# A change to a kernel

A Trainium2 kernel in Tile. Each change is traced through the code before it is run; then its result is given, and at the end why.

## The inputs

From the reference program:

~~~python
D_MODEL = 1024
BATCH = 1
SEQ = 1024
DEPTH = 1
N_MEM = 256
EPS = 1e-6
S5_WIDTH = D_MODEL // 2
S5_GROUP = 16
S5_GROUPS = S5_WIDTH // S5_GROUP
S5_STATE = 64
DT_MIN = 1e-3
DT_MAX = 1e-1
M_WIDTH = D_MODEL // 2
M_HEADS = 4
M_HEAD_DIM = M_WIDTH // M_HEADS
M_CONV = 4
M_CHUNK = 128
X_HEADS = 4
X_HEAD_DIM = D_MODEL // X_HEADS
D_FF = ((8 * D_MODEL // 3 + 255) // 256) * 256
FFN_CONV = 3
IN_WIDTHS = (S5_WIDTH, M_WIDTH, M_WIDTH, M_WIDTH, M_WIDTH, M_HEADS, M_HEADS, 2 * D_MODEL)
IN_WIDTH = sum(IN_WIDTHS)
kernel_name = "hybrid_s5_mlstm_gated_xattn_convffn"
~~~

The reference program's inputs, by name, type and shape:

~~~text
x: float32 [1, 1024, 1024]
mem: float32 [1, 256, 1024]
mix_norm_g: float32 [1, 1024]
w_in: float32 [1, 1024, 4616]
s5_lam_re: float32 [1, 32, 64]
s5_lam_im: float32 [1, 32, 64]
s5_b_re: float32 [1, 32, 64, 16]
s5_b_im: float32 [1, 32, 64, 16]
s5_c_re: float32 [1, 32, 16, 64]
s5_c_im: float32 [1, 32, 16, 64]
s5_d: float32 [1, 32, 16]
s5_log_dt: float32 [1, 32]
s5_w_glu: float32 [1, 512, 512]
s5_b_glu: float32 [1, 512]
m_conv_w: float32 [1, 4, 1024]
m_conv_b: float32 [1, 1024]
m_b_i: float32 [1, 4]
m_b_f: float32 [1, 4]
m_norm_g: float32 [1, 512]
w_br_s5: float32 [1, 512, 1024]
w_br_m: float32 [1, 512, 1024]
b_gate: float32 [1, 2048]
w_out: float32 [1, 1024, 1024]
x_norm_g: float32 [1, 1024]
mem_norm_g: float32 [1, 1024]
x_wq: float32 [1, 1024, 1024]
x_wkv: float32 [1, 1024, 2048]
x_wo: float32 [1, 1024, 1024]
f_norm_g: float32 [1, 1024]
f_w_up: float32 [1, 1024, 5632]
f_conv_w: float32 [1, 3, 5632]
f_conv_b: float32 [1, 5632]
f_w_down: float32 [1, 2816, 1024]
final_norm_g: float32 [1024]
~~~

## The kernel

This version passes the check below. Parts that the changes do not touch are left out, as marked.

~~~python
from contextlib import ExitStack
import math
import concourse.bass as bass
import concourse.tile as tile
from concourse import mybir
from concourse._compat import with_exitstack
from concourse.masks import make_identity
F32 = mybir.dt.float32
F32R = mybir.dt.float32r
I32 = mybir.dt.int32
AF = mybir.ActivationFunctionType
ALU = mybir.AluOpType
AX = mybir.AxisListType
PSUM = bass.MemoryType.PSUM
DRAM = bass.MemoryType.DRAM
P = 128
T = 1024
D = 1024
KD = D // P
NCH = T // P
EPS = 1e-6
MAGIC = 12582912.0
# ... lines 23 to 26 left out
DFF = 2816
NF = DFF // P
NH = 4
GROUPS = 32
CHG = 16
STATES = 64
BLK = 8
NBLK = T // BLK
PAIRS = GROUPS // 2
QP = 4
NS = 34
NX = 10
COLS = {}
# ... lines 40 to 47 left out
NCOLS = _at
def _f32r(v):
    import numpy as np
    b = np.float32(v).view(np.uint32).astype(np.int64)
    b = (b + 0x800) & ~0xFFF
    return float(np.uint32(b).view(np.float32))
# ... lines 54 to 57 left out
def hybrid_layer(ctx: ExitStack, tc: tile.TileContext, a, dbg=None):
    nc = tc.nc
    cp = ctx.enter_context(tc.tile_pool(name="cp", bufs=1))
    sp = ctx.enter_context(tc.tile_pool(name="sp", bufs=1))
    wp = ctx.enter_context(tc.tile_pool(name="wp", bufs=2))
    sm = ctx.enter_context(tc.tile_pool(name="sm", bufs=1))
    pm = ctx.enter_context(tc.tile_pool(name="pm", bufs=1, space=PSUM))
    dr = ctx.enter_context(tc.tile_pool(name="dr", bufs=1, space=DRAM))
    seq = [0]
    def nm(s):
        seq[0] += 1
        return f"{s}_{seq[0]}"
    def S(dt=F32, shape=(P, T)):
        return sp.tile(list(shape), dt, tag="S", bufs=NS, name=nm("S"))
    def X(dt=F32, shape=(P, T)):
        return sp.tile(list(shape), dt, tag="X", bufs=NX, name=nm("X"))
    def psM():
        return pm.tile([P, T], F32, tag="M", bufs=2, name=nm("M"))
    def psA():
        return pm.tile([P, 512], F32, tag="A", bufs=4, name=nm("A"))
    def small(shape, tag, bufs=1, dt=F32):
        return sm.tile(list(shape), dt, tag=tag, bufs=bufs, name=nm(tag))
    def dump(name, t, idx=None):
        if dbg is not None and name in dbg:
            d = dbg[name] if idx is None else dbg[name][idx]
            nc.sync.dma_start(out=d, in_=t)
    V, A, G, PE = nc.vector, nc.scalar, nc.gpsimd, nc.tensor
    cols = cp.tile([P, NCOLS], F32, name="cols")
    A.dma_start(out=cols, in_=a["cols"])
    def col(name, i=0, n=1):
        o, _ = COLS[name]
        return cols[:, o + i : o + i + n]
    ident = cp.tile([P, P], F32, name="ident")
    make_identity(nc, ident)
    ones = cp.tile([P, 1], F32, name="ones")
    G.memset(ones, 1.0)
    mask = cp.tile([P, P], F32, name="mask")
# ... lines 95 to 97 left out
    ctab = cp.tile([P, NBLK], F32, name="ctab")
    G.iota(ctab, pattern=[[1, NBLK]], base=0, channel_multiplier=0,
           allow_small_or_imprecise_dtypes=True)
    halfpi = cp.tile([P, 1], F32, name="halfpi")
    V.memset(halfpi, math.pi / 2)
    mhalf = cp.tile([P, 8], F32, name="mhalf")
    V.memset(mhalf, -0.5)
    def split(hi, lo, src, lo_eng=None):
        A.copy(out=hi, in_=src)
        (lo_eng or V).tensor_tensor(out=lo, in0=src, in1=hi.bitcast(F32), op=ALU.subtract)
    wcount = [0]
    def load_w(src, shape):
        fw = shape[0] * shape[1]
        raw = wp.tile([P, T], F32, tag="WR", name=nm("WR"))[:, :fw]
        nc.sync.dma_start(out=raw.rearrange("p (k n) -> p k n", k=shape[0]), in_=src)
        hi = wp.tile([P, T], F32R, tag="WH", name=nm("WH"))[:, :fw]
        lo = wp.tile([P, T], F32R, tag="WL", name=nm("WL"))[:, :fw]
        wcount[0] += 1
        split(hi, lo, raw, G if wcount[0] % 2 else V)
        return (hi.rearrange("p (k n) -> p k n", k=shape[0]),
                lo.rearrange("p (k n) -> p k n", k=shape[0]))
    def gemm_part(ps, wk, xh, xl, width, first, last):
        wh, wl = wk
        spans = [(s, min(s + 512, width)) for s in range(0, width, 512)]
        for lhsT, rhs, is_first, is_last in ((wh, xh, True, False), (wh, xl, False, False), (wl, xh, False, True)):
            for s, e in spans:
                PE.matmul(ps[:, s:e], lhsT, rhs[:, s:e], start=first and is_first, stop=last and is_last)
    def ntile(src, xs, nk=KD, width=T):
        wh, wl = load_w(src, (nk, P))
        ps = psM()
        for k in range(nk):
            gemm_part(ps, (wh[:, k, :], wl[:, k, :]), xs[k][0], xs[k][1], width, k == 0, k == nk - 1)
        return ps
    def rstd_col(sq, n, out):
        ps = psA()
        ntt = out.shape[1]
        for j in range(ntt):
            PE.matmul(ps[:, j : j + 1], sq[:, j * P : (j + 1) * P], ones[:, 0:1], start=True, stop=True)
        t = small([P, 8], "ms", 2)
        V.tensor_scalar(out=t[:, :ntt], in0=ps[:, :ntt], scalar1=1.0 / n, scalar2=EPS, op0=ALU.mult, op1=ALU.add)
        G.tensor_tensor(out=out, in0=t[:, :ntt], in1=mhalf[:, :ntt], op=ALU.pow)
    def bcast_col(cvec, halves):
        for i, ps in enumerate(halves):
            for j in range(4):
                PE.matmul(ps[:, j * P : (j + 1) * P], cvec[:, 4 * i + j : 4 * i + j + 1].broadcast_to([P, P]),
                          ident, start=True, stop=True)
    def rstd_bc(rcol, out):
        h = [psA(), psA()]
        bcast_col(rcol, h)
        for i in range(2):
            A.copy(out=out[:, 512 * i : 512 * i + 512], in_=h[i])
    def sq_acc(acc, x, first):
        if first:
            A.activation(out=acc, in_=x, func=AF.Square)
        else:
            t = X()
            A.activation(out=t, in_=x, func=AF.Square)
            V.tensor_tensor(out=acc, in0=acc, in1=t, op=ALU.add)
    def scaled_split(x, g, lo_eng=None):
        hi, lo = S(F32R), S(F32R)
        A.activation(out=hi, in_=x, func=AF.Copy, scale=g)
        V.scalar_tensor_tensor(out=lo, in0=x, scalar=g, in1=hi.bitcast(F32), op0=ALU.mult, op1=ALU.subtract)
        return hi, lo
    hx = []
    sqs = X()
    for k in range(KD):
        xr = X()
        nc.sync.dma_start(out=xr, in_=a["xT"][k])
        hx.append(scaled_split(xr, col("mix_g", k)))
        sq_acc(sqs, xr, k == 0)
    r1 = cp.tile([P, 8], F32, name="r1")
    rstd_col(sqs, D, r1)
    rb = S()
    rstd_bc(r1, rb)
    u_tiles = []
    Ud = dr.tile([512, BLK, NBLK], F32, name="Ud")
    Kd = dr.tile([GROUPS, CHG, 7 * CHG + P], F32, name="Kd")
    for j in range(4):
        ps = ntile(a["w_in"][j], hx)
        u = S()
        V.tensor_tensor(out=u.rearrange("p (s c) -> p c s", s=BLK), in0=ps.rearrange("p (c s) -> p c s", s=BLK),
                        in1=rb.rearrange("p (c s) -> p c s", s=BLK), op=ALU.mult)
        nc.sync.dma_start(out=Ud[j * P : (j + 1) * P].rearrange("p s c -> p (s c)"), in_=u)
        u_tiles.append(u)
        dump("u", u, j)
    n16 = 2 * PAIRS
    def sv(i, tile_, w=PAIRS):
        return tile_[:, i * PAIRS : i * PAIRS + w]
    def acc_exp(dst, x, w, tmp):
        n, r, p_, s_, ib = tmp
        V.tensor_scalar(out=x, in0=x, scalar1=-104.0, scalar2=89.0, op0=ALU.max, op1=ALU.min)
        V.tensor_scalar(out=n, in0=x, scalar1=LOG2E, scalar2=MAGIC, op0=ALU.mult, op1=ALU.add)
        V.tensor_scalar_add(n, n, -MAGIC)
        V.scalar_tensor_tensor(out=r, in0=n, scalar=-LN2_HI, in1=x, op0=ALU.mult, op1=ALU.add)
        V.scalar_tensor_tensor(out=r, in0=n, scalar=-LN2_LO, in1=r, op0=ALU.mult, op1=ALU.add)
        V.tensor_scalar_mul(p_, r, 1.0 / 5040)
        for c in (1.0 / 720, 1.0 / 120, 1.0 / 24, 1.0 / 6, 0.5, 1.0):
            V.scalar_tensor_tensor(out=p_, in0=p_, scalar=c, in1=r, op0=ALU.add, op1=ALU.mult)
        V.tensor_scalar_add(p_, p_, 1.0)
        V.tensor_scalar(out=s_, in0=n, scalar1=0.5, scalar2=MAGIC, op0=ALU.mult, op1=ALU.add)
        V.tensor_scalar_add(s_, s_, -MAGIC)
        V.tensor_tensor(out=n, in0=n, in1=s_, op=ALU.subtract)
        V.tensor_scalar(out=ib, in0=n, scalar1=127.0, scalar2=8388608.0, op0=ALU.add, op1=ALU.mult)
        V.tensor_tensor(out=p_, in0=p_, in1=ib.bitcast(F32), op=ALU.mult)
        V.tensor_scalar(out=ib, in0=s_, scalar1=127.0, scalar2=8388608.0, op0=ALU.add, op1=ALU.mult)
        V.tensor_tensor(out=dst, in0=p_, in1=ib.bitcast(F32), op=ALU.mult)
    def frac(dst, src, tmp):
        V.tensor_scalar(out=tmp, in0=src, scalar1=MAGIC, scalar2=-MAGIC, op0=ALU.add, op1=ALU.add)
        V.tensor_tensor(out=dst, in0=src, in1=tmp, op=ALU.subtract)
    def sincos(cos_out, sin_out, f, t1, t2, t3):
        A.activation(out=t1, in_=f, func=AF.Sin, scale=math.pi)
        A.activation(out=t2, in_=f, func=AF.Abs)
        A.activation(out=t2, in_=t2, func=AF.Sin, scale=-math.pi, bias=halfpi)
        V.scalar_tensor_tensor(out=sin_out, in0=t1, scalar=2.0, in1=t2, op0=ALU.mult, op1=ALU.mult)
        V.tensor_tensor(out=t3, in0=t1, in1=t1, op=ALU.mult)
        V.tensor_scalar(out=cos_out, in0=t3, scalar1=-2.0, scalar2=1.0, op0=ALU.mult, op1=ALU.add)
    BC = S()
    A.dma_start(out=BC, in_=a["s5_bc"])
    bcv = BC.rearrange("p (x q h) -> p x q h", x=4, q=PAIRS)
    tau_hi = small([P, PAIRS], "tau_hi")
    tau_lo = small([P, PAIRS], "tau_lo")
    rho = small([P, PAIRS], "rho")
    pw = S()[:, : 27 * PAIRS].rearrange("p (x j q) -> p x j q", x=3, j=9)
    tm = X()
    tmi = small([P, 2 * PAIRS], "tmi", 1, I32)
    lr, li = col("lam_re", 0, PAIRS), col("lam_im", 0, PAIRS)
    def tv(i, w=PAIRS):
        return tm[:, i * 2 * PAIRS : i * 2 * PAIRS + w]
    dt = tv(0)
    V.tensor_copy(out=tv(1), in_=col("log_dt", 0, PAIRS))
    acc_exp(dt, tv(1), PAIRS, (tv(2), tv(3), tv(4), tv(5), tmi[:, :PAIRS]))
    ex = tv(1, 2 * PAIRS)
    th = tv(6)
    V.tensor_tensor(out=ex[:, :PAIRS], in0=lr, in1=dt, op=ALU.mult)
    V.tensor_scalar_mul(ex[:, PAIRS:], ex[:, :PAIRS], float(BLK))
    V.tensor_tensor(out=th, in0=li, in1=dt, op=ALU.mult)
    mg = tv(7, 2 * PAIRS)
    acc_exp(mg, ex, 2 * PAIRS, (tv(2, 32), tv(3, 32), tv(4, 32), tv(5, 32), tmi))
    V.tensor_copy(out=rho, in_=mg[:, PAIRS:])
    thh = small([P, PAIRS], "thh", 1, F32R)
    V.tensor_copy(out=thh, in_=th)
    thf = thh.bitcast(F32)
    thl = tv(8)
    V.tensor_tensor(out=thl, in0=th, in1=thf, op=ALU.subtract)
# ... lines 242 to 250 left out
        V.tensor_tensor(out=fb, in0=fb, in1=fc, op=ALU.add)
        V.scalar_tensor_tensor(out=fb, in0=thf, scalar=TC3 * m, in1=fb, op0=ALU.mult, op1=ALU.add)
        V.scalar_tensor_tensor(out=fb, in0=thl, scalar=TC2 * m, in1=fb, op0=ALU.mult, op1=ALU.add)
# ... lines 254 to 266 left out
    V.tensor_tensor(out=pw[:, 0, 1, :], in0=mg[:, :PAIRS], in1=cs, op=ALU.mult)
    V.tensor_tensor(out=pw[:, 1, 1, :], in0=mg[:, :PAIRS], in1=sn, op=ALU.mult)
    def cmul(dr_, di_, ar, ai, br, bi, t1, t2, t3, t4, eng=None):
        e = eng or V
        e.tensor_tensor(out=t1, in0=ar, in1=br, op=ALU.mult)
        e.tensor_tensor(out=t2, in0=ai, in1=bi, op=ALU.mult)
        e.tensor_tensor(out=t3, in0=ar, in1=bi, op=ALU.mult)
        e.tensor_tensor(out=t4, in0=ai, in1=br, op=ALU.mult)
        e.tensor_tensor(out=dr_, in0=t1, in1=t2, op=ALU.subtract)
        e.tensor_tensor(out=di_, in0=t3, in1=t4, op=ALU.add)
# ... lines 277 to 288 left out
    V.tensor_tensor(out=c1, in0=lr, in1=lr, op=ALU.mult)
    V.tensor_tensor(out=c2, in0=li, in1=li, op=ALU.mult)
    V.tensor_tensor(out=c1, in0=c1, in1=c2, op=ALU.add)
    V.reciprocal(out=c1, in_=c1)
    V.tensor_tensor(out=c2, in0=am, in1=lr, op=ALU.mult)
    V.tensor_tensor(out=c3, in0=ai, in1=li, op=ALU.mult)
    V.tensor_tensor(out=c2, in0=c2, in1=c3, op=ALU.add)
    V.tensor_tensor(out=c2, in0=c2, in1=c1, op=ALU.mult)
    V.tensor_tensor(out=c3, in0=ai, in1=lr, op=ALU.mult)
    V.tensor_tensor(out=c4, in0=am, in1=li, op=ALU.mult)
    V.tensor_tensor(out=c3, in0=c3, in1=c4, op=ALU.subtract)
    V.tensor_tensor(out=c3, in0=c3, in1=c1, op=ALU.mult)
# ... lines 301 to 308 left out
    y_tiles = []
    def s5_quarter(qi):
# ... lines 311 to 314 left out
        tt = [t_[i // 2][:, (i % 2) * 512 : (i % 2) * 512 + 512] for i in range(4)]
        t4 = [t.rearrange("p (q j h) -> p q j h", q=QP, j=BLK) for t in tt]
        def bco(x, nj):
            return bcv[:, x, q0 : q0 + QP, :].unsqueeze(2).broadcast_to([P, QP, nj, CHG])
        def pwo(x, j0, nj):
            return pw[:, x, j0 : j0 + nj, q0 : q0 + QP].rearrange("p j q -> p q j").unsqueeze(3).broadcast_to([P, QP, nj, CHG])
# ... lines 321 to 346 left out
        A.copy(out=kk, in_=pk[0:32, :])
# ... lines 348 to 360 left out
        for j in range(BLK):
            nc.sync.dma_start(out=xgv[j * CHG : (j + 1) * CHG],
                              in_=Ud[qi * P : (qi + 1) * P, BLK - 1 - j, :].rearrange("(g h) c -> h g c", h=CHG))
            A.dma_start(out=dtv[j * CHG : (j + 1) * CHG],
                        in_=Kd[qi * 8 : qi * 8 + 8, :, j * CHG : j * CHG + P].rearrange("g h k -> h g k"))
        tb_ = X()
        Tr = tb_[:, :512].rearrange("p (q c) -> p q c", q=QP)
        Ti = tb_[:, 512:].rearrange("p (q c) -> p q c", q=QP)
        ta = [X(), X()]
        aa = [ta[i // 2][:, (i % 2) * 512 : (i % 2) * 512 + 512].rearrange("p (q c) -> p q c", q=QP) for i in range(4)]
        cb = ctab.unsqueeze(1).broadcast_to([P, QP, NBLK])
        V.tensor_tensor(out=aa[0], in0=cb, in1=tau_hi[:, q0 : q0 + QP].unsqueeze(2).broadcast_to([P, QP, NBLK]), op=ALU.mult)
        frac(aa[0], aa[0], aa[1])
        V.tensor_tensor(out=aa[1], in0=cb, in1=tau_lo[:, q0 : q0 + QP].unsqueeze(2).broadcast_to([P, QP, NBLK]), op=ALU.mult)
        V.tensor_tensor(out=aa[0], in0=aa[0], in1=aa[1], op=ALU.add)
        sincos(Tr, Ti, aa[0], aa[1], aa[2], aa[3])
        pf = [psA(), psA()]
        for q in range(QP):
            for x in range(2):
                for g in range(2):
                    PE.matmul(pf[x][64 * g : 64 * g + 64, q * P : (q + 1) * P], abtv[:, x, q, 64 * g : 64 * g + 64],
                              xgv[:, 2 * q + g, :], start=True, stop=True)
        pfv = [p.rearrange("p (q c) -> p q c", q=QP) for p in pf]
        gz = X()
# ... lines 385 to 388 left out
        V.tensor_tensor(out=cc[0], in0=Tr, in1=pfv[0], op=ALU.mult)
        V.tensor_tensor(out=cc[1], in0=Ti, in1=pfv[1], op=ALU.mult)
        V.tensor_tensor(out=cc[2], in0=Tr, in1=pfv[1], op=ALU.mult)
        V.tensor_tensor(out=cc[3], in0=Ti, in1=pfv[0], op=ALU.mult)
# ... lines 393 to 402 left out
        L = NBLK - 1
        V.tensor_tensor(out=cc[0], in0=Tr, in1=Gr, op=ALU.mult)
        G.tensor_tensor(out=cc[1], in0=Ti, in1=Gi, op=ALU.mult)
        V.tensor_tensor(out=cc[2], in0=Tr, in1=Gi, op=ALU.mult)
        G.tensor_tensor(out=cc[3], in0=Ti, in1=Gr, op=ALU.mult)
        V.tensor_tensor(out=Sr[:, :, 1:], in0=cc[0][:, :, :L], in1=cc[1][:, :, :L], op=ALU.subtract)
        V.tensor_tensor(out=Si[:, :, 1:], in0=cc[2][:, :, :L], in1=cc[3][:, :, :L], op=ALU.add)
        py = [psA(), psA()]
        for g in range(2):
            rows = slice(64 * g, 64 * g + 64)
            for q in range(QP):
                o = py[g][:, q * P : (q + 1) * P]
                PE.matmul(o, xgv[:, 2 * q + g, :], dtv[:, 2 * q + g, :], start=True, stop=False)
                PE.matmul(o, Sr[rows, q, :], carv[rows, q, 1:9, :].rearrange("p j h -> p (j h)"), start=False, stop=False)
                PE.matmul(o, Si[rows, q, :], caiv[rows, q, 1:9, :].rearrange("p j h -> p (j h)"), start=False, stop=True)
        yt = X()
        ytv = yt.rearrange("p (s q g h) -> p s q g h", s=BLK, q=QP, g=2)
        for g in range(2):
            A.copy(out=ytv[:, :, :, g, :].rearrange("p s q h -> p q s h"),
                   in_=py[g].rearrange("p (q s h) -> p q s h", q=QP, s=BLK))
        u = u_tiles[qi]
        for i in range(2):
            pt = psA()
            for s in range(4):
                PE.transpose(pt[:, s * P : (s + 1) * P], ytv[:, 4 * i + s].rearrange("p q g h -> p (q g h)"), ident)
            uh = u[:, 512 * i : 512 * i + 512]
            V.scalar_tensor_tensor(out=uh, in0=uh, scalar=col("s5_d", qi), in1=pt, op0=ALU.mult, op1=ALU.add)
        y = S()
        A.activation(out=y.rearrange("p (c s) -> p s c", s=BLK), in_=u.rearrange("p (s c) -> p s c", s=BLK),
                     func=AF.Gelu_apprx_tanh)
        y_tiles.append(y)
        dump("y0", y, qi)
    for qi in range(4):
        s5_quarter(qi)
    v_tiles = [S() for _ in range(4)]
    def vview(tt):
        return v_tiles[tt // 2][:, (tt % 2) * 512 : (tt % 2) * 512 + 512]
    wif = small([P, KD, 8], "wif")
    A.dma_start(out=wif, in_=a["w_if"])
    wifh = small([P, KD, 8], "wifh", 1, F32R)
    wifl = small([P, KD, 8], "wifl", 1, F32R)
    split(wifh, wifl, wif)
    gate_if = small([P, 2, NH, NCH], "gate_if")
    for half in range(2):
        wv = []
        for kk_ in range(2):
            raw = wp.tile([P, T], F32, tag="WR", name=nm("WR"))
            nc.sync.dma_start(out=raw.rearrange("p (k n) -> p k n", k=4), in_=a["w_v"][half, kk_])
            hi, lo = S(F32R), S(F32R)
            split(hi, lo, raw)
            wv.append((hi.rearrange("p (k n) -> p k n", k=4), lo.rearrange("p (k n) -> p k n", k=4)))
        for tt in range(NCH):
            ps = psM()
            tok = slice(tt * P, tt * P + P)
            for k in range(KD):
                wh, wl = wv[k // 4][0][:, k % 4, :], wv[k // 4][1][:, k % 4, :]
                xh, xl = hx[k][0][:, tok], hx[k][1][:, tok]
                f, l = k == 0, k == KD - 1
                PE.matmul(ps[:, :256], xh, wh, start=f, stop=False)
                PE.matmul(ps[:, :256], xh, wl, start=False, stop=False)
                PE.matmul(ps[:, :256], xl, wh, start=False, stop=l)
                if half == 0:
                    PE.matmul(ps[:, 512:520], xh, wifh[:, k, :], start=f, stop=False)
                    PE.matmul(ps[:, 512:520], xh, wifl[:, k, :], start=False, stop=False)
                    PE.matmul(ps[:, 512:520], xl, wifh[:, k, :], start=False, stop=l)
            A.activation(out=vview(tt)[:, half * 256 : half * 256 + 256], in_=ps[:, :256], func=AF.Copy, scale=r1[:, tt : tt + 1])
            if half == 0:
                V.tensor_scalar(out=gate_if[:, :, :, tt], in0=ps[:, 512:520].rearrange("p (x h) -> p x h", x=2),
                                scalar1=r1[:, tt : tt + 1], scalar2=None, op0=ALU.mult)
    for tt in range(NCH):
        dump("v", vview(tt), tt)
    gr = S()
    def row(i):
        return gr[0:32, i * P : (i + 1) * P]
    pg = psA()
    for x in range(2):
        PE.transpose(pg[0:32, x * P : (x + 1) * P], gate_if[:, x].rearrange("p h c -> p (h c)"), ident)
    ig, xf, ls, bcum, aa_, cmax, Mx, tmpr = [row(i) for i in range(8)]
    bi, bf = col("b_i")[0:32], col("b_f")[0:32]
    V.tensor_scalar(out=ig, in0=pg[0:32, 0:P], scalar1=bi, scalar2=None, op0=ALU.add)
    V.tensor_scalar(out=xf, in0=pg[0:32, P : 2 * P], scalar1=bf, scalar2=None, op0=ALU.add)
    A.activation(out=ls, in_=xf, func=AF.Abs)
    A.activation(out=ls, in_=ls, func=AF.Sigmoid)
    A.activation(out=ls, in_=ls, func=AF.Ln)
    V.scalar_tensor_tensor(out=ls, in0=xf, scalar=0.0, in1=ls, op0=ALU.min, op1=ALU.add)
    one_r = ones[0:32, 0:1].broadcast_to([32, P])
    V.tensor_tensor_scan(out=bcum, data0=one_r, data1=ls, initial=0.0, op0=ALU.mult, op1=ALU.add)
    V.tensor_tensor(out=aa_, in0=ig, in1=bcum, op=ALU.subtract)
    V.tensor_tensor_scan(out=cmax, data0=one_r, data1=aa_, initial=-3e38, op0=ALU.mult, op1=ALU.max)
    gm = small([P, 8], "gm")
    V.tensor_copy(out=gm[0:32, 0:1], in_=bcum[:, P - 1 : P])
    V.tensor_tensor(out=gm[0:32, 1:2], in0=bcum[:, P - 1 : P], in1=cmax[:, P - 1 : P], op=ALU.add)
    pg2 = psA()
    for i in range(2):
        PE.matmul(pg2[0:1, 32 * i : 32 * i + 32], gm[0:32, i : i + 1], ident[0:32, 0:32], start=True, stop=True)
    mr = S()[:, : 192].rearrange("p (x c) -> p x c", x=6)
    V.tensor_copy(out=mr[0:1, 0:2, :].rearrange("p x c -> p (x c)"), in_=pg2[0:1, 0:64])
    for h in range(NH):
        hs = slice(8 * h, 8 * h + 8)
        V.tensor_tensor_scan(out=mr[0:1, 2, hs], data0=mr[0:1, 0, hs], data1=mr[0:1, 1, hs], initial=0.0,
                             op0=ALU.add, op1=ALU.max)
# ... lines 504 to 506 left out
    V.tensor_copy(out=mpv[:, :, 1:], in_=mnv[:, :, : NCH - 1])
    V.tensor_tensor(out=mr[0:1, 4, :], in0=mr[0:1, 0, :], in1=mr[0:1, 3, :], op=ALU.add)
    V.tensor_tensor(out=mr[0:1, 4, :], in0=mr[0:1, 4, :], in1=mr[0:1, 2, :], op=ALU.subtract)
    A.activation(out=mr[0:1, 4, :], in_=mr[0:1, 4, :], func=AF.Exp)
    pg3 = psA()
    PE.matmul(pg3[:, 0:32], ones[0:1, 0:1].broadcast_to([1, P]), mr[0:1, 4, :], start=True, stop=True)
    PE.matmul(pg3[0:32, 32:33], mr[0:1, 2, :], ones[0:1, 0:1], start=True, stop=True)
    PE.matmul(pg3[0:32, 33:34], mr[0:1, 3, :], ones[0:1, 0:1], start=True, stop=True)
    decay = small([P, 32], "decay")
    V.tensor_copy(out=decay, in_=pg3[:, 0:32])
    V.tensor_copy(out=gm[0:32, 2:4], in_=pg3[0:32, 32:34])
    mn_c, mp_c = gm[0:32, 2:3], gm[0:32, 3:4]
    V.tensor_scalar(out=Mx, in0=cmax, scalar1=mp_c, scalar2=None, op0=ALU.max)
    V.tensor_tensor(out=gm[0:32, 4:5], in0=gm[0:32, 0:1], in1=mn_c, op=ALU.subtract)
    V.tensor_tensor(out=ls, in0=bcum, in1=Mx, op=ALU.add)
    A.activation(out=ls, in_=ls, func=AF.Exp, scale=-1.0)
    A.activation(out=xf, in_=Mx, func=AF.Exp, scale=-1.0, bias=mp_c)
    A.activation(out=ig, in_=aa_, func=AF.Exp, bias=gm[0:32, 4:5])
    V.tensor_scalar_mul(cmax, Mx, -1.0)
    Rd = dr.tile([2, 32, P], F32, name="Rd")
    nc.sync.dma_start(out=Rd[0], in_=cmax)
    nc.sync.dma_start(out=Rd[1], in_=xf)
    pg4 = psA()
    for i, r_ in enumerate((aa_, ls, ig)):
        PE.transpose(pg4[:, 32 * i : 32 * i + 32], r_, ident[0:32, 0:32])
    gcol = small([P, 3, 32], "gcol")
    V.tensor_copy(out=gcol[:, 0:2].rearrange("p x c -> p (x c)"), in_=pg4[:, 0:64])
    DSC = P ** -0.5
    V.tensor_scalar_mul(gcol[:, 2], pg4[:, 64:96], DSC)
    dump("gcol", gcol.rearrange("p x c -> p (x c)"))
    def proj_head(h):
        qk = []
        for i in range(2):
            ps = ntile(a["w_in"][4 + 4 * i + h], hx)
            raw, acc = X(), S()
            V.tensor_tensor(out=raw, in0=ps, in1=rb, op=ALU.mult)
            ct = 4 * i + h
            A.activation(out=acc, in_=raw, func=AF.Identity, scale=col("mcw", 4 * ct + 3), bias=col("mcb", ct))
            for d_ in range(1, 4):
                V.scalar_tensor_tensor(out=acc[:, d_:], in0=raw[:, : T - d_], scalar=col("mcw", 4 * ct + 3 - d_),
                                       in1=acc[:, d_:], op0=ALU.mult, op1=ALU.add)
            A.activation(out=acc, in_=acc, func=AF.Silu)
            qk.append(acc)
        ps = ntile(a["w_in"][12 + h], hx)
        so = S()
        V.tensor_tensor(out=so, in0=ps, in1=rb, op=ALU.mult)
        A.activation(out=so, in_=so, func=AF.Sigmoid)
        dump("q", qk[0], h)
        dump("k", qk[1], h)
        return qk[0], qk[1], so
    def mlstm_head(h, qt, kt, so):
        c8 = slice(8 * h, 8 * h + 8)
        dm, qw = X(), X()
        for i, t_ in ((0, dm), (1, qw)):
            nc.sync.dma_start(out=t_, in_=Rd[i, c8].rearrange("c t -> (c t)").partition_broadcast(P))
        G.tensor_tensor(out=dm.rearrange("p (c t) -> p c t", c=NCH), in0=dm.rearrange("p (c t) -> p c t", c=NCH),
                        in1=mask.unsqueeze(1).broadcast_to([P, NCH, P]), op=ALU.add)
        for c in range(NCH):
            A.activation(out=dm[:, c * P : (c + 1) * P], in_=dm[:, c * P : (c + 1) * P], func=AF.Exp,
                         bias=gcol[:, 0, 8 * h + c : 8 * h + c + 1])
        G.tensor_tensor(out=qw, in0=qt, in1=qw, op=ALU.mult)
        kw, Cs = X(), X()
        ncol = small([P, NCH], "ncol", 2)
        for i in range(2):
            pt = psA()
            for c in range(4):
                PE.transpose(pt[:, c * P : (c + 1) * P], kt[:, (4 * i + c) * P : (4 * i + c + 1) * P], ident)
            V.tensor_tensor(out=kw[:, 512 * i : 512 * i + 512].rearrange("p (c d) -> p c d", c=4),
                            in0=pt.rearrange("p (c d) -> p c d", c=4),
                            in1=gcol[:, 2, 8 * h + 4 * i : 8 * h + 4 * i + 4].unsqueeze(2).broadcast_to([P, 4, P]), op=ALU.mult)
        pn = psA()
        for c in range(NCH - 1):
            PE.matmul(pn[:, c : c + 1], kw[:, c * P : (c + 1) * P], ones[:, 0:1], start=True, stop=True)
        V.tensor_copy(out=ncol[:, 1:2], in_=pn[:, 0:1])
        for c in range(1, NCH - 1):
            V.scalar_tensor_tensor(out=ncol[:, c + 1 : c + 2], in0=ncol[:, c : c + 1], scalar=decay[:, 8 * h + c : 8 * h + c + 1],
                                   in1=pn[:, c : c + 1], op0=ALU.mult, op1=ALU.add)
        for i in range(2):
            pc = psA()
            for c in range(4 * i, min(4 * i + 4, NCH - 1)):
                cs_ = slice((c % 4) * P, (c % 4) * P + P)
                PE.matmul(pc[:, cs_], kw[:, c * P : (c + 1) * P], vview(c)[:, h * P : (h + 1) * P], start=True, stop=True)
            for c in range(4 * i, min(4 * i + 4, NCH - 1)):
                cs_ = slice((c % 4) * P, (c % 4) * P + P)
                o = Cs[:, (c + 1) * P : (c + 2) * P]
                if c == 0:
# ... lines 593 to 596 left out
        for i in range(2):
            pq = psA()
            for c in range(4 * i, 4 * i + 4):
                cs_ = slice(c * P, c * P + P)
                PE.matmul(pq[:, (c % 4) * P : (c % 4) * P + P], kt[:, cs_], qt[:, cs_], start=True, stop=True)
            dh = dm[:, 512 * i : 512 * i + 512]
            V.scalar_tensor_tensor(out=dh, in0=pq, scalar=DSC, in1=dh, op0=ALU.mult, op1=ALU.mult)
        pd = psA()
        for c in range(NCH):
            cs_ = slice(c * P, c * P + P)
            PE.matmul(pd[:, c : c + 1], dm[:, cs_], ones[:, 0:1], start=True, stop=c == 0)
            if c:
                PE.matmul(pd[:, c : c + 1], qw[:, cs_], ncol[:, c : c + 1], start=False, stop=True)
        dc = small([P, 4, NCH], "dc", 2)
        V.tensor_copy(out=dc[:, 0], in_=pd[:, :NCH])
        V.scalar_tensor_tensor(out=dc[:, 1], in0=dc[:, 0], scalar=-1.0, in1=dc[:, 0], op0=ALU.mult, op1=ALU.max)
        V.tensor_tensor(out=dc[:, 1], in0=dc[:, 1], in1=gcol[:, 1, c8], op=ALU.max)
        V.reciprocal(out=dc[:, 0], in_=dc[:, 1])
        for i in range(2):
            pq = psA()
            for c in range(4 * i, 4 * i + 4):
                cs_ = slice(c * P, c * P + P)
                o = pq[:, (c % 4) * P : (c % 4) * P + P]
                PE.matmul(o, vview(c)[:, h * P : (h + 1) * P], dm[:, cs_], start=True, stop=c == 0)
                if c:
                    PE.matmul(o, Cs[:, cs_], qw[:, cs_], start=False, stop=True)
            sh = so[:, 512 * i : 512 * i + 512]
            V.tensor_tensor(out=sh, in0=sh, in1=pq, op=ALU.mult)
        sq = X()
        A.activation(out=sq, in_=so, func=AF.Square)
        ps_ = psA()
        for c in range(NCH):
            PE.matmul(ps_[:, c : c + 1], sq[:, c * P : (c + 1) * P], ones[:, 0:1], start=True, stop=True)
        rec = dc[:, 0]
        V.tensor_tensor(out=dc[:, 1], in0=rec, in1=rec, op=ALU.mult)
        V.tensor_tensor(out=dc[:, 1], in0=dc[:, 1], in1=ps_[:, :NCH], op=ALU.mult)
        V.tensor_scalar(out=dc[:, 1], in0=dc[:, 1], scalar1=1.0 / P, scalar2=EPS, op0=ALU.mult, op1=ALU.add)
        G.tensor_tensor(out=dc[:, 2], in0=dc[:, 1], in1=mhalf, op=ALU.pow)
        V.tensor_tensor(out=dc[:, 3], in0=dc[:, 2], in1=rec, op=ALU.mult)
        hb = [psA(), psA()]
        bcast_col(dc[:, 3], hb)
        for i in range(2):
            sh = so[:, 512 * i : 512 * i + 512]
            V.scalar_tensor_tensor(out=sh, in0=sh, scalar=col("m_g", h), in1=hb[i], op0=ALU.mult, op1=ALU.mult)
        dump("ym", so, h)
        return so
    hp = [proj_head(0), proj_head(1)]
    ysp = []
    for j in range(4):
        hi, lo = X(F32R), X(F32R)
        split(hi, lo, y_tiles[j])
        ysp.append((hi, lo))
    for j in range(4):
        ps = ntile(a["w_glu"][j], ysp, nk=4)
        sg = X()
        A.activation(out=sg, in_=ps, func=AF.Sigmoid, bias=col("b_glu", j))
        G.tensor_tensor(out=y_tiles[j], in0=y_tiles[j], in1=sg, op=ALU.mult)
        dump("y2", y_tiles[j], j)
    ym = []
    for h in range(NH):
        ym.append(mlstm_head(h, *hp[h]))
        if h + 2 < NH:
            hp.append(proj_head(h + 2))
    def split_new(src, lo_eng=None):
        hi, lo = S(F32R), S(F32R)
        split(hi, lo, src, lo_eng)
        return hi, lo
    y5s = [split_new(y_tiles[j]) for j in range(4)]
    yms = [split_new(ym[j]) for j in range(4)]
    merged = []
    for n in range(KD):
        mt = X()
        for i, ys in ((0, y5s), (1, yms)):
            ps = ntile(a["w_in"][16 + 8 * i + n], hx)
            gt = X()
            V.tensor_tensor(out=gt, in0=ps, in1=rb, op=ALU.mult)
            A.activation(out=gt, in_=gt, func=AF.Sigmoid, bias=col("b_gate", 8 * i + n))
            pb = ntile(a["w_br"][i, n], ys, nk=4)
            if i == 0:
                V.tensor_tensor(out=mt, in0=gt, in1=pb, op=ALU.mult)
            else:
                V.tensor_tensor(out=gt, in0=gt, in1=pb, op=ALU.mult)
                G.tensor_tensor(out=mt, in0=mt, in1=gt, op=ALU.add)
        dump("merged", mt, n)
        merged.append(mt)
    mgs = [split_new(m) for m in merged]
    def resid(ws, xs, x_of, g_name):
        xo, xg_ = [], []
        sq = X()
        for n in range(KD):
            ps = ntile(ws[n], xs)
            xt = x_of(n)
            V.tensor_tensor(out=xt, in0=xt, in1=ps, op=ALU.add)
            xg_.append(scaled_split(xt, col(g_name, n)))
            sq_acc(sq, xt, n == 0)
            xo.append(xt)
        return xo, xg_, sq
    def x_load(n):
        t = X()
        nc.sync.dma_start(out=t, in_=a["xT"][n])
        return t
    x1, x1g, sq1 = resid(a["w_out"], mgs, x_load, "x_g")
    for n in range(KD):
        dump("x1", x1[n], n)
    r2 = cp.tile([P, 8], F32, name="r2")
    rstd_col(sq1, D, r2)
    r2s = cp.tile([P, 8], F32, name="r2s")
    V.tensor_scalar_mul(r2s, r2, 256.0 ** -0.5)
    r2n = cp.tile([P, 8], F32, name="r2n")
    V.tensor_scalar_mul(r2n, r2, -(256.0 ** -0.5))
    NM = 256
    mraw = [S(), S()]
    mv = [mraw[k // 4][:, (k % 4) * NM : (k % 4) * NM + NM] for k in range(KD)]
    msq = X()
    for i in range(2):
        nc.sync.dma_start(out=mraw[i].rearrange("p (k m) -> p k m", k=4), in_=a["memT"][i])
    mh = [(S(F32R), S(F32R)) for _ in range(2)]
    mhv = []
    for k in range(KD):
        w = slice((k % 4) * NM, (k % 4) * NM + NM)
        hi, lo = mh[k // 4][0][:, w], mh[k // 4][1][:, w]
        A.activation(out=hi, in_=mv[k], func=AF.Copy, scale=col("mem_g", k))
        V.scalar_tensor_tensor(out=lo, in0=mv[k], scalar=col("mem_g", k), in1=hi.bitcast(F32), op0=ALU.mult, op1=ALU.subtract)
        mhv.append((hi, lo))
        if k == 0:
            A.activation(out=msq[:, :NM], in_=mv[k], func=AF.Square)
        else:
            A.activation(out=msq[:, NM : 2 * NM], in_=mv[k], func=AF.Square)
            V.tensor_tensor(out=msq[:, :NM], in0=msq[:, :NM], in1=msq[:, NM : 2 * NM], op=ALU.add)
    rm = cp.tile([P, 2], F32, name="rm")
    rstd_col(msq, D, rm)
    rmb = S()[:, :NM]
    pmb = psA()
    for j in range(2):
        PE.matmul(pmb[:, j * P : (j + 1) * P], rm[:, j : j + 1].broadcast_to([P, P]), ident, start=True, stop=True)
    A.copy(out=rmb, in_=pmb[:, :NM])
# ... lines 733 to 735 left out
        ps = ntile(a["w_k"][n], mhv, width=NM)
        V.tensor_tensor(out=kv_k[n], in0=ps[:, :NM], in1=rmb, op=ALU.mult)
# ... lines 738 to 740 left out
        wh, wl = load_w(a["w_vv"][k].unsqueeze(1), (1, T))
# ... lines 742 to 750 left out
        A.activation(out=Vt[m], in_=pvs[m], func=AF.Copy, scale=rm[:, m : m + 1])
# ... lines 752 to 754 left out
        ps = ntile(a["w_q"][n], x1g)
        q_ = S()
        A.copy(out=q_, in_=ps)
        qx.append(q_)
    oT = [(S(F32R), S(F32R)) for _ in range(KD)]
    for half in range(2):
# ... lines 761 to 801 left out
    r3 = cp.tile([P, 8], F32, name="r3")
# ... lines 803 to 805 left out
    def up_conv(ct):
        ps = ntile(a["w_up"][ct], x2g)
        raw, acc = S(), S()
        V.tensor_tensor(out=raw, in0=ps, in1=rb3, op=ALU.mult)
        A.activation(out=acc, in_=raw, func=AF.Identity, scale=col("fcw", 3 * ct + 2), bias=col("fcb", ct))
        for d_ in range(1, 3):
            V.scalar_tensor_tensor(out=acc[:, d_:], in0=raw[:, : T - d_], scalar=col("fcw", 3 * ct + 2 - d_),
                                   in1=acc[:, d_:], op0=ALU.mult, op1=ALU.add)
        return acc
    FCH = 2
    def ups(fs):
        gs = []
        for f in fs:
            ga = up_conv(f)
            A.activation(out=ga, in_=ga, func=AF.Gelu_apprx_tanh)
            gb = up_conv(NF + f)
            G.tensor_tensor(out=gb, in0=ga, in1=gb, op=ALU.mult)
            gs.append(split_new(gb))
        return gs
    def downs(fs, gs):
        ws = [load_w(a["w_down"][f].unsqueeze(1), (1, T)) for f in fs]
        for n in range(KD):
            ps = psM()
            for i in range(len(fs)):
                cs_ = slice(n * P, (n + 1) * P)
                gemm_part(ps, (ws[i][0][:, 0, cs_], ws[i][1][:, 0, cs_]), gs[i][0], gs[i][1], T, i == 0, i == len(fs) - 1)
            V.tensor_tensor(out=x2[n], in0=x2[n], in1=ps, op=ALU.add)
# ... lines 833 to 840 left out
    sq3 = S()
    for n in range(KD):
        sq_acc(sq3, x2[n], n == 0)
    r4 = cp.tile([P, 8], F32, name="r4")
    rstd_col(sq3, D, r4)
    rb4 = S()
    rstd_bc(r4, rb4)
    for n in range(KD):
        V.scalar_tensor_tensor(out=x2[n], in0=x2[n], scalar=col("fin_g", n), in1=rb4, op0=ALU.mult, op1=ALU.mult)
        (nc.sync if n % 2 else A).dma_start(out=a["out"][n], in_=x2[n])
def _layout(inp):
    import numpy as np
    def c(v):
        return np.ascontiguousarray(v)
    def chan(v):
        return np.asarray(v).reshape(-1, P).T
    w_in = np.asarray(inp["w_in"])[0]
    def ntiles(w):
        k, n = w.shape
        return c(w.reshape(k // P, P, n // P, P).transpose(2, 1, 0, 3))
    o = {}
    o["xT"] = c(np.asarray(inp["x"])[0].T.reshape(KD, P, T))
    o["memT"] = c(np.asarray(inp["mem"])[0].T.reshape(2, 4, P, 256).transpose(0, 2, 1, 3))
    sel = np.concatenate([w_in[:, 0:1536], w_in[:, 2048:2560], w_in[:, 2568:4616]], axis=1)
    o["w_in"] = ntiles(sel)
    o["w_v"] = c(w_in[:, 1536:2048].reshape(2, 4, P, 2, 256).transpose(3, 0, 2, 1, 4))
    o["w_if"] = c(w_in[:, 2560:2568].reshape(KD, P, 8).transpose(1, 0, 2))
    o["w_glu"] = ntiles(np.asarray(inp["s5_w_glu"])[0])
    o["w_br"] = c(np.stack([ntiles(np.asarray(inp["w_br_s5"])[0]), ntiles(np.asarray(inp["w_br_m"])[0])]))
    o["w_out"] = ntiles(np.asarray(inp["w_out"])[0])
    o["w_q"] = ntiles(np.asarray(inp["x_wq"])[0])
    wkv = np.asarray(inp["x_wkv"])[0]
    o["w_k"] = ntiles(wkv[:, :D])
    o["w_vv"] = c(wkv[:, D:].reshape(KD, P, D))
    o["w_o"] = ntiles(np.asarray(inp["x_wo"])[0])
    o["w_up"] = ntiles(np.asarray(inp["f_w_up"])[0])
    o["w_down"] = c(np.asarray(inp["f_w_down"])[0].reshape(NF, P, D))
    def pairs(v):
        v = np.asarray(v)[0]
        return v.reshape(PAIRS, 2, STATES, *v.shape[2:]).transpose(1, 2, 0, *range(3, v.ndim + 1)).reshape(P, -1)
    o["s5_bc"] = c(np.concatenate([
        pairs(inp["s5_b_re"]), pairs(inp["s5_b_im"]),
        pairs(np.asarray(inp["s5_c_re"]).transpose(0, 1, 3, 2)), pairs(np.asarray(inp["s5_c_im"]).transpose(0, 1, 3, 2))], axis=1))
    parts = {
        "mix_g": chan(inp["mix_norm_g"]), "x_g": chan(inp["x_norm_g"]), "f_g": chan(inp["f_norm_g"]),
        "fin_g": chan(inp["final_norm_g"]), "mem_g": chan(inp["mem_norm_g"]), "b_gate": chan(inp["b_gate"]),
        "s5_d": chan(inp["s5_d"]), "b_glu": chan(inp["s5_b_glu"]), "m_g": chan(inp["m_norm_g"]),
        "mcw": np.asarray(inp["m_conv_w"])[0].reshape(4, 8, P).transpose(2, 1, 0).reshape(P, 32),
        "mcb": chan(inp["m_conv_b"]),
        "fcw": np.asarray(inp["f_conv_w"])[0].reshape(3, 44, P).transpose(2, 1, 0).reshape(P, 132),
        "fcb": chan(inp["f_conv_b"]),
        "lam_re": pairs(inp["s5_lam_re"]), "lam_im": pairs(inp["s5_lam_im"]),
        "log_dt": np.repeat(np.asarray(inp["s5_log_dt"])[0].reshape(PAIRS, 2).T, STATES, axis=0),
    }
    for n in ("b_i", "b_f"):
        parts[n] = np.zeros((P, 1), np.float32)
        parts[n][:32, 0] = np.repeat(np.asarray(inp["m_" + n])[0], 8)
    o["cols"] = c(np.concatenate([parts[n] for n in COLS], axis=1))
    return o
def build(shapes, debug=None):
    import concourse.bacc as bacc
    nc = bacc.Bacc("TRN2", target_bir_lowering=False, num_devices=1)
    a = {}
    for n, s in shapes.items():
        a[n] = nc.dram_tensor(f"in_{n}_dram", s, F32, kind="ExternalInput").ap()
    a["out"] = nc.dram_tensor("out_0_dram", (KD, P, T), F32, kind="ExternalOutput").ap()
    dbg = None
    if debug:
        dbg = {n: nc.dram_tensor(f"dbg_{n}", s, F32, kind="ExternalOutput").ap() for n, s in debug.items()}
    with tile.TileContext(nc) as tc:
        hybrid_layer(tc, a, dbg)
    return nc
def kernel(**inputs):
    import numpy as np
    from concourse.bass_utils import run_bass_kernel_spmd
    o = _layout(inputs)
    nc = build({n: v.shape for n, v in o.items()})
    r = run_bass_kernel_spmd(nc, [{f"in_{n}_dram": v for n, v in o.items()}], core_ids=[0])
    out = r.results[0]["out_0_dram"]
    return np.ascontiguousarray(out.reshape(D, T).T).reshape(1, T, D)
~~~

## The check

Each version is built for the chip and then run in the instruction-level simulator with its race detector on. The run must end, and the outputs must be finite and agree with the reference within bounds. A version can fail by a data race, a semaphore race, a deadlock, NaN or inf, wrong values, a read of memory that it has not written, or a refusal by the build. The simulator fills memory that was never written with NaN and refuses most reads of bytes that still belong to an earlier tile. Tile gives a tile its slot at its first write; tiles of one tag take their slots in the order in which the code first writes them, while other ready work may be reordered; a deadlock over slots is found when the kernel is built.

## Change 1, to the kernel above

~~~diff
--- before.py
+++ after.py
@@ -160,11 +160,22 @@
         return hi, lo
     hx = []
     sqs = X()
+    pu = [psM(), psM()]
+    pu2 = [[psA(), psA()], [psA(), psA()]]
+    pus = [[p[:, :512], p[:, 512:]] for p in pu] + pu2
     for k in range(KD):
         xr = X()
         nc.sync.dma_start(out=xr, in_=a["xT"][k])
+        wh, wl = load_w(a["w_u"][k].unsqueeze(1), (1, 512))
         hx.append(scaled_split(xr, col("mix_g", k)))
         sq_acc(sqs, xr, k == 0)
+        xh, xl = hx[k]
+        for j in range(4):
+            cj = slice(j * P, (j + 1) * P)
+            for w_, x_, f, l in ((wh, xh, True, False), (wh, xl, False, False), (wl, xh, False, True)):
+                for i in range(2):
+                    PE.matmul(pus[j][i], w_[:, 0, cj], x_[:, 512 * i : 512 * i + 512],
+                              start=k == 0 and f, stop=k == KD - 1 and l)
     r1 = cp.tile([P, 8], F32, name="r1")
     rstd_col(sqs, D, r1)
     rb = S()
@@ -173,10 +184,11 @@
     Ud = dr.tile([512, BLK, NBLK], F32, name="Ud")
     Kd = dr.tile([GROUPS, CHG, 7 * CHG + P], F32, name="Kd")
     for j in range(4):
-        ps = ntile(a["w_in"][j], hx)
         u = S()
-        V.tensor_tensor(out=u.rearrange("p (s c) -> p c s", s=BLK), in0=ps.rearrange("p (c s) -> p c s", s=BLK),
-                        in1=rb.rearrange("p (c s) -> p c s", s=BLK), op=ALU.mult)
+        for i in range(2):
+            V.tensor_tensor(out=u.rearrange("p (s c) -> p c s", s=BLK)[:, 64 * i : 64 * i + 64],
+                            in0=pus[j][i].rearrange("p (c s) -> p c s", s=BLK),
+                            in1=rb[:, 512 * i : 512 * i + 512].rearrange("p (c s) -> p c s", s=BLK), op=ALU.mult)
         nc.sync.dma_start(out=Ud[j * P : (j + 1) * P].rearrange("p s c -> p (s c)"), in_=u)
         u_tiles.append(u)
         dump("u", u, j)
@@ -421,53 +433,47 @@
             A.copy(out=ytv[:, :, :, g, :].rearrange("p s q h -> p q s h"),
                    in_=py[g].rearrange("p (q s h) -> p q s h", q=QP, s=BLK))
         u = u_tiles[qi]
+        yu = X()
         for i in range(2):
             pt = psA()
             for s in range(4):
                 PE.transpose(pt[:, s * P : (s + 1) * P], ytv[:, 4 * i + s].rearrange("p q g h -> p (q g h)"), ident)
-            uh = u[:, 512 * i : 512 * i + 512]
-            V.scalar_tensor_tensor(out=uh, in0=uh, scalar=col("s5_d", qi), in1=pt, op0=ALU.mult, op1=ALU.add)
-        y = S()
-        A.activation(out=y.rearrange("p (c s) -> p s c", s=BLK), in_=u.rearrange("p (s c) -> p s c", s=BLK),
+            V.scalar_tensor_tensor(out=yu[:, 512 * i : 512 * i + 512], in0=u[:, 512 * i : 512 * i + 512],
+                                   scalar=col("s5_d", qi), in1=pt, op0=ALU.mult, op1=ALU.add)
+        A.activation(out=u.rearrange("p (c s) -> p s c", s=BLK), in_=yu.rearrange("p (s c) -> p s c", s=BLK),
                      func=AF.Gelu_apprx_tanh)
-        y_tiles.append(y)
-        dump("y0", y, qi)
+        y_tiles.append(u)
+        dump("y0", u, qi)
     for qi in range(4):
         s5_quarter(qi)
     v_tiles = [S() for _ in range(4)]
     def vview(tt):
         return v_tiles[tt // 2][:, (tt % 2) * 512 : (tt % 2) * 512 + 512]
-    wif = small([P, KD, 8], "wif")
-    A.dma_start(out=wif, in_=a["w_if"])
-    wifh = small([P, KD, 8], "wifh", 1, F32R)
-    wifl = small([P, KD, 8], "wifl", 1, F32R)
-    split(wifh, wifl, wif)
     gate_if = small([P, 2, NH, NCH], "gate_if")
+    KG = ((0, 3), (3, 6), (6, 8))
     for half in range(2):
         wv = []
-        for kk_ in range(2):
-            raw = wp.tile([P, T], F32, tag="WR", name=nm("WR"))
-            nc.sync.dma_start(out=raw.rearrange("p (k n) -> p k n", k=4), in_=a["w_v"][half, kk_])
-            hi, lo = S(F32R), S(F32R)
+        for k0, k1 in KG:
+            n_ = (k1 - k0) * 260
+            raw = wp.tile([P, T], F32, tag="WR", name=nm("WR"))[:, :n_]
+            nc.sync.dma_start(out=raw.rearrange("p (k n) -> p k n", n=260), in_=a["w_v"][half, k0:k1].rearrange("k p n -> p k n"))
+            hi, lo = S(F32R)[:, :n_], S(F32R)[:, :n_]
             split(hi, lo, raw)
-            wv.append((hi.rearrange("p (k n) -> p k n", k=4), lo.rearrange("p (k n) -> p k n", k=4)))
+            for k in range(k0, k1):
+                wv.append((hi[:, (k - k0) * 260 : (k - k0 + 1) * 260], lo[:, (k - k0) * 260 : (k - k0 + 1) * 260]))
         for tt in range(NCH):
-            ps = psM()
+            ps = psM()[:, :260]
             tok = slice(tt * P, tt * P + P)
             for k in range(KD):
-                wh, wl = wv[k // 4][0][:, k % 4, :], wv[k // 4][1][:, k % 4, :]
+                wh, wl = wv[k]
                 xh, xl = hx[k][0][:, tok], hx[k][1][:, tok]
-                f, l = k == 0, k == KD - 1
-                PE.matmul(ps[:, :256], xh, wh, start=f, stop=False)
-                PE.matmul(ps[:, :256], xh, wl, start=False, stop=False)
-                PE.matmul(ps[:, :256], xl, wh, start=False, stop=l)
-                if half == 0:
-                    PE.matmul(ps[:, 512:520], xh, wifh[:, k, :], start=f, stop=False)
-                    PE.matmul(ps[:, 512:520], xh, wifl[:, k, :], start=False, stop=False)
-                    PE.matmul(ps[:, 512:520], xl, wifh[:, k, :], start=False, stop=l)
-            A.activation(out=vview(tt)[:, half * 256 : half * 256 + 256], in_=ps[:, :256], func=AF.Copy, scale=r1[:, tt : tt + 1])
-            if half == 0:
-                V.tensor_scalar(out=gate_if[:, :, :, tt], in0=ps[:, 512:520].rearrange("p (x h) -> p x h", x=2),
+                PE.matmul(ps, xh, wh, start=k == 0, stop=False)
+                PE.matmul(ps, xh, wl, start=False, stop=False)
+                PE.matmul(ps, xl, wh, start=False, stop=k == KD - 1)
+            nv = 260 - 8 * half
+            A.activation(out=vview(tt)[:, half * 260 : half * 260 + nv], in_=ps[:, :nv], func=AF.Copy, scale=r1[:, tt : tt + 1])
+            if half == 1:
+                V.tensor_scalar(out=gate_if[:, :, :, tt], in0=ps[:, 252:260].rearrange("p (x h) -> p x h", x=2),
                                 scalar1=r1[:, tt : tt + 1], scalar2=None, op0=ALU.mult)
     for tt in range(NCH):
         dump("v", vview(tt), tt)
@@ -537,7 +543,7 @@
     def proj_head(h):
         qk = []
         for i in range(2):
-            ps = ntile(a["w_in"][4 + 4 * i + h], hx)
+            ps = ntile(a["w_in"][4 * i + h], hx)
             raw, acc = X(), S()
             V.tensor_tensor(out=raw, in0=ps, in1=rb, op=ALU.mult)
             ct = 4 * i + h
@@ -547,7 +553,7 @@
                                        in1=acc[:, d_:], op0=ALU.mult, op1=ALU.add)
             A.activation(out=acc, in_=acc, func=AF.Silu)
             qk.append(acc)
-        ps = ntile(a["w_in"][12 + h], hx)
+        ps = ntile(a["w_in"][8 + h], hx)
         so = S()
         V.tensor_tensor(out=so, in0=ps, in1=rb, op=ALU.mult)
         A.activation(out=so, in_=so, func=AF.Sigmoid)
@@ -667,7 +673,7 @@
     for n in range(KD):
         mt = X()
         for i, ys in ((0, y5s), (1, yms)):
-            ps = ntile(a["w_in"][16 + 8 * i + n], hx)
+            ps = ntile(a["w_in"][12 + 8 * i + n], hx)
             gt = X()
             V.tensor_tensor(out=gt, in0=ps, in1=rb, op=ALU.mult)
             A.activation(out=gt, in_=gt, func=AF.Sigmoid, bias=col("b_gate", 8 * i + n))
@@ -861,10 +867,11 @@
     o = {}
     o["xT"] = c(np.asarray(inp["x"])[0].T.reshape(KD, P, T))
     o["memT"] = c(np.asarray(inp["mem"])[0].T.reshape(2, 4, P, 256).transpose(0, 2, 1, 3))
-    sel = np.concatenate([w_in[:, 0:1536], w_in[:, 2048:2560], w_in[:, 2568:4616]], axis=1)
+    sel = np.concatenate([w_in[:, 512:1536], w_in[:, 2048:2560], w_in[:, 2568:4616]], axis=1)
     o["w_in"] = ntiles(sel)
-    o["w_v"] = c(w_in[:, 1536:2048].reshape(2, 4, P, 2, 256).transpose(3, 0, 2, 1, 4))
-    o["w_if"] = c(w_in[:, 2560:2568].reshape(KD, P, 8).transpose(1, 0, 2))
+    o["w_u"] = c(w_in[:, :512].reshape(KD, P, 512))
+    vif = np.concatenate([w_in[:, 1536:2048], w_in[:, 2560:2568]], axis=1)
+    o["w_v"] = c(vif.reshape(KD, P, 2, 260).transpose(2, 0, 1, 3))
     o["w_glu"] = ntiles(np.asarray(inp["s5_w_glu"])[0])
     o["w_br"] = c(np.stack([ntiles(np.asarray(inp["w_br_s5"])[0]), ntiles(np.asarray(inp["w_br_m"])[0])]))
     o["w_out"] = ntiles(np.asarray(inp["w_out"])[0])
~~~

### Trace

1. Hunks in diff order.
 - Input loop: `pu` takes two `psM()` tiles and `pu2` four `psA()` tiles. Each `k` loads `a["w_u"][k]` as (1, 512) through tags WR, WH, WL and issues 24 matmuls into `pus[j][i]`.
 - u loop: `ntile` is removed; two Vector multiplies per `j` read `pus[j][0..1]` and `rb` and write halves of `u`.
 - `s5_quarter` tail: new X tile `yu`; the Gelu now writes into `u`, and the S tile `y` is gone.
 - Value projection: the `wif` tiles are removed; six S tiles per half hold 260-column slices; `ps` is `psM()[:, :260]`; gates come from columns 252:260 of half 1.
 - `proj_head` and the merge: `w_in` tile indices drop by 4.
 - `_layout`: `sel` starts at 512; `w_u` is new; `w_v` has shape (2, 8, 128, 260); `w_if` is dropped.

2. PSUM space. `psM` is `[P, T]` F32, 4096 bytes per partition, two banks; `bufs=2` makes four banks. `psA` is `[P, 512]` F32, one bank; `bufs=4` makes four banks. The sum is 8 banks, all that the Trainium skill gives a partition in its PSUM page. The pools fit exactly, and no spare bank exists beyond the tags' own slots.

3. Are the accumulators legal as groups? `pus[0] = [p[:, :512], p[:, 512:]]` puts halves in separate banks, and each `pu2` tile is its own bank, so eight groups sit in eight banks. In each bank `start` is true only at k=0 with the first triple entry `(wh, xh, True, False)`, and `stop` only at k=7 with `(wl, xh, False, True)`. That is 3 × 8 = 24 matmuls per bank, one `start` among them. No group shares a bank with another, so no `has_written` clearing reaches a neighbour. The arithmetic is closed.

4. Operands of the new matmuls. `a["w_u"][k]` is [128, 512]; `unsqueeze(1)` gives [128, 1, 512], and `raw.rearrange("p (k n) -> p k n", k=1)` matches. `w_[:, 0, cj]` is [128, 128], and `x_[:, 512*i : 512*i+512]` is [128, 512], both F32R; the output is 512 fp32, one bank. `build` creates `a["w_u"]` from the shapes of `_layout`, so the name exists. WR, WH and WL have two slots; the third load waits for the k=0 matmuls, which depend on nothing later.

5. X use in the input loop: `sqs` stays, `xr` is one per trip and `sq_acc` takes a temporary for k≥1. Each is released by Scalar and Vector readers in the same trip. Ten slots suffice, so this loop can run to k=7.

6. Who holds the `psA` slots when the loop ends? At k=0, j=2 the first write goes to `pu2[0][0]`, then `pu2[0][1]`; at j=3 to `pu2[1][0]` and `pu2[1][1]`. That is four first writes on tag A, slots 0 to 3 all taken. The only later readers of those tiles are the Vector multiplies of the u loop at j=2 and j=3: `in0=pus[j][i].rearrange("p (c s) -> p c s", s=BLK)`. A slot goes free only after them.

7. What stands between the loop and those readers? `rstd_col(sqs, D, r1)` begins with `ps = psA()` and writes `ps[:, j : j + 1]` by matmul. That is the fifth tile of tag A by first write. It needs one of slots 0 to 3, hence the multiply at j=2 or j=3. Could that multiply go ahead first? Its second operand is `in1=rb[:, 512 * i : 512 * i + 512]`.
 `rb` is written by `rstd_bc(r1, rb)`, through `h = [psA(), psA()]`, `bcast_col(rcol, h)` and `A.copy(out=out[:, 512 * i : 512 * i + 512], in_=h[i])`. `bcast_col` reads `r1`, whose only writer is the `G.tensor_tensor(out=out, ...)` at the end of `rstd_col`, which depends on `t`, read from the fifth A tile's `ps`.

8. The cycle, written as waits:
 - fifth A tile's first write waits for the release of a `pu2` tile;
 - that release waits for a u-loop multiply at j≥2;
 - the multiply waits for `rb`;
 - `rb` waits for `r1`;
 - `r1` waits for the fifth A tile.

 Could reordering break it? Tiles of one tag are first written in code order, and all four `pu2` tiles get their first write at k=0, before `rstd_col` is reached. The fifth A tile cannot jump ahead of them. Would freeing the `pu` tiles help? j=0 and j=1 use tag M, whose slots cannot serve tag A, and their multiplies also need `rb`. In the earlier version `rstd_col` and `rstd_bc` ran with all four A slots idle; the change itself removed that. The cycle holds on every schedule.

9. Remaining places, briefly. u loop geometry: `u.rearrange("p (s c) -> p c s", s=8)[:, 64*i : 64*i+64]` covers blocks c = 64i..64i+63, and 512 tokens of the half are 64 blocks of 8; the same positions are read from `rb`. The halves join to 128 blocks.

10. `w_in` indices: `sel` is now 1024 + 512 + 2048 = 3584 columns, 28 tiles. q uses 0..3, k 4..7, the output gate 8..11, and the branch gates `12 + 8 * i + n` reach 12..27. The last index, 27, is the last tile.

11. Value projection: half 0 holds columns 0..259 of `vif`, half 1 holds 260..519. `nv` is 260, then 252; `vview(tt)` is filled 0:260 and 260:512. Columns 252:260 of half 1 are columns 512..519, the eight gate columns, in x-then-head order as before. The group of three k has 780 columns of 1024, the last has 520. `ps` of 260 columns lies in the first bank of an M tile, with one group in it. Every read column was written.

12. S count there: six weight tiles a half against four before, while four `y` tiles are gone. Part of `s5_quarter` is left out, so a total cannot be formed, but growth is not positive. `u_tiles` kept as `y_tiles` replaces a tile that was already live.

13. In `s5_quarter`, `yu` halves are both written by `V.scalar_tensor_tensor` before the Gelu reads the whole tile; `u` is read by those first and then overwritten. Tile's tracking orders Vector and Scalar here, and the earlier DMA of `u` to `Ud` is a read that it orders too.

14. Weighing. The layout, indices and groups hold. The one fault is the tag A slot cycle in steps 6 to 8: four long-lived `psA` accumulators against `bufs=4`, whose readers need `rb`, which needs three more `psA` tiles. It depends on no timing and arises before any result is produced. The build should report that slots cannot be allocated, a deadlock over slots, so a deadlock is forecast.

Verdict before the run: it deadlocks (chance of passing: 3 in 100).

### Result

The version deadlocked.

~~~text
DeadlockException: Deadlock detected!
Tile WR_210_1278 (needed by I-1279, InstDMACopy from kernel.py::459) is waiting for a slot of tag 'WR' of pool 'wp' (bufs=2); all of that tag's slots are held by WR_204_1266, WR_207_1272.
Tile A_63_410 (needed by I-411, InstMatmult from kernel.py::135) is waiting for a slot of tag 'A' of pool 'pm' (bufs=4); all of that tag's slots are held by A_4_95, A_5_96, A_6_97, A_7_98.
If the tiles on a line above must be live at the same time, raise bufs= for their tag or give some of them another tag.
  line 924, in kernel: nc = build({n: v.shape for n, v in o.items()})
  line 917, in build: with tile.TileContext(nc) as tc:
~~~

## Trying a fix

Steps 6 to 8 found this: the waiting A_63_410 is the `rstd_col` tile, and A_4_95 to A_7_98 are the four `pu2` accumulators. The WR_210_1278 wait is likely its consequence. Copying `pu2` out before `rstd_col` frees the slots without needing `rb`.

~~~diff
--- before.py
+++ after.py
@@ -177,4 +177,9 @@
                     PE.matmul(pus[j][i], w_[:, 0, cj], x_[:, 512 * i : 512 * i + 512],
                               start=k == 0 and f, stop=k == KD - 1 and l)
+    for j in range(2, 4):
+        ur = X()
+        for i in range(2):
+            A.copy(out=ur[:, 512 * i : 512 * i + 512], in_=pus[j][i])
+        pus[j] = [ur[:, :512], ur[:, 512:]]
     r1 = cp.tile([P, 8], F32, name="r1")
     rstd_col(sqs, D, r1)
~~~

Each `pu2` tile now has its last reader before `rstd_col`, and that copy needs only its finished matmuls, so all four A slots come free. The `pu` tiles wait for `rb` without blocking it. Two X tiles stay live beside `sqs`, three of ten. The remaining risk is a second fault hidden behind the first: likely X pressure from `yu` or S pressure from the six weight tiles, where lines are left out. Chance of passing: 88 in 100.

The patched version passed the check.

The run confirms that the four copies break the cycle, and with it the `WR` wait went. It does not test one copied pair alone, and the patched version was not run on a chip. The patch cures the fault and keeps the whole change. It adds four Scalar copies and holds two X slots until the u loop. Copying only the j=3 pair would by count leave `rstd_col` and `rstd_bc` enough slots.

## Why change 1 failed

A tile of tag `A` can be first written only when one of the four slots is free, and tiles of one tag are first written in code order. That order comes from the check's text. That a slot stays held until the tile's last reader is inferred from the message, which speaks of tiles that "must be live at the same time". Before the change, u went through tag `M`, and no `A` tile was live when `rstd_col` began.

On a chip. The build stops while the instructions are being ordered, so no program exists and nothing reaches a chip.

The trace in hindsight. The forecast was right, and steps 6 to 8 decided it. The recount agrees: one tile in `rstd_col` and two in `rstd_bc` make the "three more `psA` tiles" of step 14. One side claim is false: step 12's "growth is not positive" does not hold for the tiles live during the value projection. In the earlier version the last printed reader of each `u` was its Gelu, so four `y` tiles were live there; now four `u` tiles are live in their place, and the six weight tiles a half are two more than before. The deadlock does not rest on that step.

The message's `WR` line was not foreseen, but it does not alter the cause. The trace named no second fault, and the run showed none. The patched version keeps the 260-column projection, `yu` and the reuse of `u`, so steps 11 and 13 are settled for the simulator, and so is it that the `S` slots suffice in spite of that growth.

To carry over. When accumulators are kept live across a loop, count the slots of their tag that they leave free against the tiles of that tag that must be live at the same time before the accumulators' readers can run. Tiles that are live one after another can share a slot, but with no slot left even one such tile closes the cycle.
